# A change to a kernel

A Trainium2 kernel in Tile. Each change is traced through the code before it is run; then its result is given, and at the end why.

## The inputs

From the reference program:

~~~python
D_MODEL = 1024
BATCH = 1
SEQ = 2048
DEPTH = 1
DEC_BATCH = 1
DEC_SEQ = 64
PAST_LEN = 128
CHUNK = 64
D_CONV = D_MODEL // 2
CONV_W = 3
D_RWKV = D_MODEL // 2
HEAD_SIZE = 64
N_HEADS = D_RWKV // HEAD_SIZE
D_DECAY_LORA = 64
D_AAA_LORA = 64
D_GATE_LORA = 128
LN_X_EPS = 64e-5
D_FF = ((8 * D_MODEL // 3 + 255) // 256) * 256
RMS_EPS = 1e-6
OFF_CONV_X = 0
OFF_CONV_B = D_CONV
OFF_CONV_C = 2 * D_CONV
OFF_RWKV = 3 * D_CONV
RWKV_COLS = 3 * D_RWKV + D_DECAY_LORA + D_AAA_LORA + D_GATE_LORA
OFF_GATE = OFF_RWKV + RWKV_COLS
IN_COLS = OFF_GATE + 2 * D_MODEL
R_R = 0
R_K = D_RWKV
R_V = 2 * D_RWKV
R_W = 3 * D_RWKV
R_A = R_W + D_DECAY_LORA
R_G = R_A + D_AAA_LORA
kernel_name = "hybrid_conv_rwkv7_streaming_step"
_drawn_inputs = setup_inputs
def setup_inputs(seed: int = 0) -> dict:
    key = jax.random.key(seed)
    ks = jax.random.split(key, 32)
    nrm = lambda i, shape, s: jax.random.normal(ks[i], shape, jnp.float32) * s
    L = DEPTH
    return {
        "x_prompt": nrm(0, (BATCH, SEQ, D_MODEL), 1.0),
        "x_sample": nrm(1, (DEC_BATCH, DEC_SEQ, D_MODEL), 1.0),
        "state_conv": nrm(2, (L, DEC_BATCH, CONV_W - 1, D_CONV), 1.0),
        "state_shift": nrm(3, (L, DEC_BATCH, RWKV_COLS), 1.0),
        "state_wkv": nrm(4, (L, DEC_BATCH, N_HEADS, HEAD_SIZE, HEAD_SIZE), 0.3),
        "norm_mix_pre": 1.0 + nrm(5, (L, D_MODEL), 0.05),
        "norm_mix_post": 1.0 + nrm(6, (L, D_MODEL), 0.05),
        "w_in": nrm(7, (L, D_MODEL, IN_COLS), D_MODEL ** -0.5),
        "mu_shift": jax.random.uniform(ks[8], (L, RWKV_COLS), jnp.float32, 0.1, 0.9),
        "conv_w": nrm(9, (L, CONV_W, D_CONV), CONV_W ** -0.5),
        "w_decay0": nrm(10, (L, D_RWKV), 0.5) - 0.5,
        "w_decay2": nrm(11, (L, D_DECAY_LORA, D_RWKV), 0.1),
        "a0": nrm(12, (L, D_RWKV), 0.1),
        "a2": nrm(13, (L, D_AAA_LORA, D_RWKV), 0.5 * D_AAA_LORA ** -0.5),
        "g2": nrm(14, (L, D_GATE_LORA, D_RWKV), D_GATE_LORA ** -0.5),
        "k_k": 0.85 + nrm(15, (L, D_RWKV), 0.05),
        "k_a": 1.0 + nrm(16, (L, D_RWKV), 0.05),
        "r_k": nrm(17, (L, N_HEADS, HEAD_SIZE), 0.1),
        "ln_x_w": 1.0 + nrm(18, (L, D_RWKV), 0.05),
        "ln_x_b": nrm(19, (L, D_RWKV), 0.01),
        "w_conv_out": nrm(20, (L, D_CONV, D_MODEL), D_CONV ** -0.5),
        "w_rwkv_out": nrm(21, (L, D_RWKV, D_MODEL), D_RWKV ** -0.5),
        "w_o": nrm(22, (L, D_MODEL, D_MODEL), D_MODEL ** -0.5),
        "norm_ffn_pre": 1.0 + nrm(23, (L, D_MODEL), 0.05),
        "norm_ffn_post": 1.0 + nrm(24, (L, D_MODEL), 0.05),
        "w_ffn_up": nrm(25, (L, D_MODEL, 2 * D_FF), D_MODEL ** -0.5),
        "w_ffn_down": nrm(26, (L, D_FF, D_MODEL), D_FF ** -0.5),
    }
def setup_inputs(seed=0):
    import zlib
    import numpy as np
    out = dict(_drawn_inputs(seed))
    spreads = {}
    factors = {'k_k': 17.843, 'ln_x_w': 3.225, 'ln_x_b': 26.8}
    for name, (base, spread) in spreads.items():
        noise = np.random.default_rng([zlib.crc32(name.encode()), seed]).standard_normal(out[name].shape)
        drawn = base * np.exp(spread * noise) if base else spread * noise
        out[name] = __import__('jax').numpy.asarray(drawn.astype(out[name].dtype))
    for name, factor in factors.items():
        out[name] = (out[name] * factor).astype(out[name].dtype)
    return out
~~~

## The kernel

This version passes the check below. Parts that the changes do not touch are left out, as marked.

~~~python
import math
from contextlib import ExitStack
import numpy as np
import concourse.bass as bass
import concourse.tile as tile
from concourse import mybir
F32 = mybir.dt.float32
F32R = mybir.dt.float32r
BF16 = mybir.dt.bfloat16
AF = mybir.ActivationFunctionType
ALU = mybir.AluOpType
AX = mybir.AxisListType
P = 128
D = 1024
SEQ = 2048
DEC = 64
T = SEQ + DEC
# ... lines 18 to 20 left out
HS = 64
CH = 64
RC = 1792
DFF = 2816
KT = D // P
NF = DFF // P
EPS = 1e-6
# ... lines 28 to 33 stand in the diff
    return [(q * NQ, NB), (q * NQ + NB, NB)]
def segments(t0, n):
    if t0 + n <= SEQ:
        return [(0, n, False)]
    return [(0, SEQ - t0, False), (SEQ - t0, DEC, True)]
CONSTS, CPACK = {}, 0
for _n, _w in (("g_mpre", 8), ("g_mpost", 8), ("g_fpre", 8), ("g_fpost", 8), ("mu", 14), ("cw", 12), ("w0", 4), ("a0", 4),
               ("k_k", 4), ("k_a", 4), ("r_k", 4), ("lnw", 4), ("lnb", 4), ("ident", 128), ("bones", 128), ("amask", 128)):
    CONSTS[_n] = (CPACK, _w)
    CPACK += _w
class Trunk:
    def __init__(self, ctx, tc, i, o):
        self.tc, self.nc, self.i, self.o = tc, tc.nc, i, o
        self.const = ctx.enter_context(tc.tile_pool(name="const", bufs=1))
        self.wp = ctx.enter_context(tc.tile_pool(name="wp", bufs=2))
# ... lines 49 to 52 left out
    def load_consts(self):
# ... lines 54 to 61 left out
        self.bones_r = self.const.tile([P, P], F32R, name="bones_r")
        nc.vector.tensor_copy(out=self.bones_r, in_=self.bones)
        self.eps = self.const.tile([P, 1], F32, name="eps")
        nc.vector.memset(self.eps, EPS)
        self.epsx = self.const.tile([P, 1], F32, name="epsx")
# ... lines 67 to 73 stand in the diff
        self.cv_s = d.tile([4, P, T], F32, name="cv_s")
        self.yr_s = d.tile([4, P, T], F32, name="yr_s")
        self.x1_s = d.tile([KT, P, T], F32, name="x1_s")
    def mm(self, out, lhsT, rhs, **kw):
        n = 1
        for d in rhs.shape[1:]:
            n *= d
        self.t += n * (1 if rhs.dtype == F32R else 4) / 2400 + 0.005
        self.nc.tensor.matmul(out, lhsT, rhs, **kw)
# ... lines 83 to 85 left out
    def weights(self, src, kt=KT):
        nc = self.nc
        raw = self.wp.tile([P, KT, P], F32, name="w_raw", bufs=2)
        hi = self.wp.tile([P, KT, P], F32R, name="w_hi", bufs=WBUFS)
        lo = self.wp.tile([P, KT, P], F32R, name="w_lo", bufs=WBUFS)
        nc.sync.dma_start(out=raw[:, :kt], in_=src)
        nc.scalar.copy(out=hi[:, :kt], in_=raw[:, :kt])
        nc.vector.tensor_tensor(out=lo[:, :kt], in0=raw[:, :kt], in1=hi[:, :kt].bitcast(F32), op=ALU.subtract)
        return hi, lo
    def mm3(self, ps, w, r, kts, rk0=0, first=True, last=True):
        mm = self.mm
        n = len(kts)
        for j, k in enumerate(kts):
            wh, wl = w[0][:, k, :], w[1][:, k, :]
            rh, rl = r[rk0 + j] if isinstance(r, list) else (r[0][:, rk0 + j, :], r[1][:, rk0 + j, :])
            mm(ps, wh, rh, start=first and j == 0, stop=False)
            mm(ps, wh, rl, start=False, stop=False)
            mm(ps, wl, rh, start=False, stop=last and j == n - 1)
    def mmps(self):
        return self.psum.tile([P, 512], F32, name="mm", bufs=self.mmbufs)
    def rstd(self, pool, acc, n):
        nc = self.nc
        ps = self.mmps()
        self.mm(ps[:, :n], self.ones, acc[:, :n], start=True, stop=True)
        rs = pool.tile([P, NB], F32, name="rs", bufs=2)
        nc.scalar.activation(out=rs[:, :n], in_=ps[:, :n], func=AF.Sqrt, bias=self.eps[:, 0:1], scale=1.0 / D)
        nc.vector.reciprocal(out=rs[:, :n], in_=rs[:, :n])
        return rs
    def square_add(self, pool, acc, x, n, j):
        nc = self.nc
        if j == 0:
            nc.scalar.activation(out=acc[:, :n], in_=x, func=AF.Square)
        else:
            sq = pool.tile([P, NB], F32, name="hf", bufs=2)
            nc.scalar.activation(out=sq[:, :n], in_=x, func=AF.Square)
            nc.vector.tensor_tensor(out=acc[:, :n], in0=acc[:, :n], in1=sq[:, :n], op=ALU.add)
    def split(self, hi, lo, x, eng=None):
        nc = self.nc
        nc.scalar.copy(out=hi, in_=x)
        (eng or nc.vector).tensor_tensor(out=lo, in0=x, in1=hi.bitcast(F32), op=ALU.subtract)
    def xload(self, pool, src, k, t0, n):
        x = pool.tile([P, 2, NB], F32, name="x", bufs=3)
        self.nc.sync.dma_start(out=x[:, :, :n], in_=src[k:k + 2, :, t0:t0 + n].rearrange("k p t -> p k t"))
        return x[:, 0, :n], x[:, 1, :n]
    def sums(self, pool, src, t0, n):
        acc = pool.tile([P, NB], F32, name="acc", bufs=2)
        for k in range(0, KT, 2):
            for j, x in enumerate(self.xload(pool, src, k, t0, n)):
                self.square_add(pool, acc, x, n, k + j)
        return acc
    def apply(self, pool, src, t0, n, g, rs):
        nc = self.nc
        h = []
        for k in range(0, KT, 2):
            for j, x in enumerate(self.xload(pool, src, k, t0, n)):
                hi = pool.tile([P, NB], F32R, name="h_hi", bufs=self.hbufs)
                lo = pool.tile([P, NB], F32R, name="h_lo", bufs=self.hbufs)
                hf = pool.tile([P, NB], F32, name="hf", bufs=2)
                nc.vector.scalar_tensor_tensor(out=hf[:, :n], in0=x, scalar=g[:, k + j:k + j + 1], in1=rs[:, :n],
                                               op0=ALU.mult, op1=ALU.mult)
                self.split(hi[:, :n], lo[:, :n], hf[:, :n])
                h.append((hi[:, :n], lo[:, :n]))
        return h
    def proj_sums(self, q):
        return [self.sums(self.pa, self.i["x"], t0, n) for t0, n in halves(q)]
    def proj_rstd(self, q, acc):
        return [self.rstd(self.pa, a, n) for a, (t0, n) in zip(acc, halves(q))]
    def proj_apply(self, q, j, rs):
        t0, n = halves(q)[j]
        return self.apply(self.pa, self.i["x"], t0, n, self.g_mpre, rs)
    def phase_a_setup(self, pool):
        nc = self.nc
        self.pa = pool
        self.pr_hist = pool.tile([P, 14], F32, name="pr_hist", bufs=1)
        nc.vector.memset(self.pr_hist, 0.0)
        self.u_hist = pool.tile([P, 4, 2], F32, name="u_hist", bufs=1)
        nc.vector.memset(self.u_hist, 0.0)
        self.pr_hist_s = pool.tile([P, 14], F32, name="pr_hist_s", bufs=1)
        nc.sync.dma_start(out=self.pr_hist_s, in_=self.i["state_shift"])
# ... lines 165 to 173 stand in the diff
        yield
        self.mm3(ps[:, :n], w, h, range(KT // 2, KT), rk0=KT // 2, first=False)
        return ps
# ... lines 177 to 182 stand in the diff
        for b, (s0, sn, sample) in enumerate(segments(t0, n)):
            hist = self.pr_hist_s if sample else self.pr_hist
            b += s0
            nc.gpsimd.tensor_copy(out=pr[:, b:b + 1], in_=hist[:, c:c + 1])
            nc.scalar.copy(out=pr[:, b + 1:b + 1 + sn], in_=ps[:, s0:s0 + sn])
            nc.gpsimd.tensor_copy(out=hist[:, c:c + 1], in_=pr[:, b + sn:b + sn + 1])
            d = pool.tile([P, NB], F32, name="prd", bufs=2)
            nc.gpsimd.tensor_tensor(out=d[:, :sn], in0=pr[:, b:b + sn], in1=pr[:, b + 1:b + 1 + sn], op=ALU.subtract)
# ... lines 191 to 221 stand in the diff
                self.lora_in[nm] = self.two_parts(nm, f, n)
# ... lines 223 to 267 stand in the diff
        nc = self.nc
        st = self.wp.tile([P, KT, P], F32R, name="w_hi", bufs=WBUFS)
        g = self.wp.tile([P, KT, P], F32R, name="w_lo", bufs=WBUFS)
        raw = self.wp.tile([P, KT, P], F32, name="w_raw", bufs=2)
        nc.sync.dma_start(out=raw, in_=self.i["wa2"])
        nc.scalar.copy(out=st, in_=raw)
        nc.vector.tensor_tensor(out=st[64:128], in0=raw[64:128], in1=st[64:128].bitcast(F32), op=ALU.subtract)
        raw = self.wp.tile([P, KT, P], F32, name="w_raw", bufs=2)
        nc.sync.dma_start(out=raw[:, 0:4], in_=self.i["g2"])
        nc.scalar.copy(out=g[:, 0:4], in_=raw[:, 0:4])
        nc.vector.tensor_tensor(out=g[:, 4:8], in0=raw[:, 0:4], in1=g[:, 0:4].bitcast(F32), op=ALU.subtract)
        return st, g
    def lora_unit(self, q, j, w):
# ... lines 281 to 288 stand in the diff
                    self.mm(ps[:, :n], g[:, c, :], hi[:, :n], start=True, stop=False)
                    self.mm(ps[:, :n], g[:, c, :], lo[:, :n], start=False, stop=False)
                    self.mm(ps[:, :n], g[:, 4 + c, :], hi[:, :n], start=False, stop=True)
# ... lines 292 to 321 stand in the diff
            y = pool.tile([P, NB], F32, name="prd", bufs=2)
            for b, (s0, sn, sample) in enumerate(segments(t0, n)):
                b = s0 + 2 * b
                ys = y[:, s0:s0 + sn]
                nc.scalar.activation(out=ys, in_=u[:, b:b + sn], func=AF.Copy, scale=self.cw[:, c, 0:1])
                for tap in (1, 2):
                    nc.vector.scalar_tensor_tensor(out=ys, in0=u[:, b + tap:b + tap + sn], scalar=self.cw[:, c, tap:tap + 1],
                                                   in1=ys, op0=ALU.mult, op1=ALU.add)
            nc.vector.tensor_tensor(out=y[:, :n], in0=ps[:, :n], in1=y[:, :n], op=ALU.mult)
            self.store(self.cv_s[c, :, t0:t0 + n], y[:, :n])
    def gate_unit(self, q, j, c, w, h):
        pool, nc = self.pa, self.nc
        t0, n = halves(q)[j]
        ps = yield from self.project(w, h, n)
        g = pool.tile([P, NB], F32, name="psv", bufs=4)
        nc.scalar.activation(out=g[:, :n], in_=ps[:, :n], func=AF.Sigmoid)
        nc.scalar.dma_start(out=self.gt_s[c, :, t0:t0 + n], in_=g[:, :n])
# ... lines 339 to 403 stand in the diff
        nc.sync.dma_start(out=self.o["shift_sample"], in_=self.pr_hist_s)
        nc.sync.dma_start(out=self.o["conv_prompt"], in_=self.u_hist)
        nc.sync.dma_start(out=self.o["conv_sample"], in_=self.u_hist_s)
    def scan_setup(self, pool):
        nc = self.nc
        self.sp = pool
# ... lines 410 to 417 stand in the diff
        self.cur = 0
    def tr(self):
        return self.psum.tile([P, 4, P], F32, name="tr", bufs=1)
    def pu(self):
        return self.psum.tile([P, 8, CH], F32, name="pu", bufs=1)
    def scan_prep(self, grp):
        nc, pool = self.nc, self.sp
        off, nch = grp["off"], grp["nch"]
        n = nch * CH
        def big(name, bufs=1):
# ... lines 428 to 432 left out
        sg = load("sg", self.sg_s)
        v = load("v", self.v_s)
        ks = pool.tile([P, 12, n], F32, name="kbk", bufs=1)
        nc.sync.dma_start(out=ks, in_=self.ks_s[:, :, off:off + n].rearrange("c p t -> p c t"))
        ks = ks.rearrange("p (c s) t -> p c s t", s=3)
        kk, b_, kf = ks[:, :, 0], ks[:, :, 1], ks[:, :, 2]
        r = load("r", self.r_s)
        yield 5
        nc.vector.tensor_tensor_scan(out=sg.rearrange("p c t -> p (c t)"),
                                     data0=self.smask[:, 0:4 * nch].rearrange("p c t -> p (c t)"),
                                     data1=sg.rearrange("p c t -> p (c t)"), initial=0.0, op0=ALU.mult, op1=ALU.add)
        ep = pool.tile([P, 4 * nch, CH + 1], F32, name="ep", bufs=1)
        nc.gpsimd.memset(ep[:, :, 0:1], 1.0)
        nc.scalar.activation(out=ep[:, :, 1:CH + 1], in_=sg.rearrange("p c (j t) -> p (c j) t", t=CH), func=AF.Exp, scale=-KAPPA)
        en = sg
        nc.scalar.activation(out=en, in_=sg, func=AF.Exp, scale=KAPPA)
        vt = self.tr()
# ... lines 450 to 452 left out
        for c in range(nch):
            uv = pool.tile([P, 4, P], F32, name="uv", bufs=4)
            nc.scalar.copy(out=uv[64:128], in_=vt[c * CH:c * CH + CH])
            uvs.append(uv)
        yield 1
        epv = ep.rearrange("p (c j) t -> p c j t", j=nch)
        asc = self.dram.tile([nch * 16, CH // 2, CH // 2], F32, name="asc", bufs=2)
        chunks = grp["chunks"] = []
        for c in range(nch):
            t0 = c * CH
            uv = uvs[c]
            ar = pool.tile([P, 4, P], F32, name="ar", bufs=4)
# ... lines 465 to 475 stand in the diff
            aa = pool.tile([P, 8, CH], F32, name="aa", bufs=2)
            aq = pool.tile([P, 8, CH], F32, name="aq", bufs=4)
# ... lines 478 to 485 stand in the diff
                yield 1.5
            z = self.tr()
            for p in range(4):
                self.transpose(z[:, p, :], bk[:, p, :], self.ident)
            bkt = pool.tile([P, 4, P], F32, name="bkt", bufs=4)
            nc.scalar.copy(out=bkt, in_=z)
            cc = pool.tile([P, 4], F32, name="cc", bufs=4)
            nc.gpsimd.tensor_copy(out=cc, in_=epv[:, :, c, CH])
            for b in range(2):
                s0 = (c * 2 + b) * 8
                nc.sync.dma_start(out=asc[s0:s0 + 8].rearrange("s u t -> u s t"),
                                  in_=aa[32 * b:32 * b + 32, :, 32 * b:32 * b + 32])
            pu = self.pu()
            for s in range(8):
                self.mm(pu[0:64, s, :], aa[64:128, s, :], uv[64:128, s // 2, (s % 2) * 64:(s % 2) * 64 + 64], start=True, stop=True)
            nc.scalar.copy(out=uv[0:64], in_=pu[0:64].rearrange("t (p h) i -> t p (h i)", h=2))
            chunks.append(dict(uv=uv, ar=ar, aa=aa, aq=aq, bkt=bkt, cc=cc))
            yield 1
        ns = nch * 16
        np_ = 4 * ns
        al = pool.tile([P, 32, 32], F32, name="al", bufs=1)
        for j in range(4):
            nc.sync.dma_start(out=al[j * ns:(j + 1) * ns], in_=asc)
        ti = pool.tile([P, 8, 32], F32, name="ti", bufs=1)
        nc.sync.dma_start(out=ti[0:np_], in_=self.i["eye" if nch == 2 else "eye1"])
# ... lines 511 to 517 stand in the diff
            nc.vector.tensor_tensor(out=ti[0:np_, :, u + 1:32], in0=ti[0:np_, :, u + 1:32], in1=tv, op=ALU.add)
            if u % 4 == 3:
                yield 1.2
        ttsc = self.dram.tile([nch * 16, 32, 32], F32, name="ttsc", bufs=2)
        for j in range(4):
            nc.sync.dma_start(out=ttsc[:, 8 * j:8 * j + 8, :], in_=ti[j * ns:(j + 1) * ns])
        for c in range(nch):
            s0, s1 = c * 16, c * 16 + 8
            tinv = pool.tile([P, 8, CH], F32, name="tinv", bufs=4)
            nc.sync.dma_start(out=tinv[0:32, :, 0:32], in_=ttsc[s0:s0 + 8].rearrange("s u t -> u s t"))
# ... lines 528 to 531 left out
        yield 8
        for c in range(nch):
# ... lines 534 to 536 left out
            yield 1
            pu = self.pu()
            for s in range(8):
                self.mm(pu[0:32, s, 0:32], aa[0:32, s, 32:64], d1[:, s, :], start=True, stop=True)
            nc.scalar.copy(out=tinv[64:96, :, 32:64], in_=pu[0:32, :, 0:32])
            yield 1
            pu = self.pu()
            for s in range(8):
                self.mm(pu[0:32, s, 0:32], tinv[64:96, s, 32:64], tinv[64:96, s, 0:32], start=True, stop=True)
            nc.scalar.copy(out=tinv[0:32, :, 32:64], in_=pu[0:32, :, 0:32])
    def scan_chain(self, grp):
        nc, pool = self.nc, self.sp
        off, nch = grp["off"], grp["nch"]
        n = nch * CH
        if off == SEQ:
            self.state_store("wkv_prompt")
            s = self.st[self.cur]
            for h in range(2):
                b = slice(64 * h, 64 * h + 64)
# ... lines 556 to 558 left out
        nc.sync.dma_start(out=g, in_=self.g_s[:, :, off:off + n].rearrange("c p t -> p c t"))
        bv = pool.tile([P, 4, n], F32, name="bv", bufs=1)
        nc.sync.dma_start(out=bv, in_=self.bv_s[:, :, off:off + n].rearrange("c p t -> p c t"))
        for c, ck in enumerate(grp["chunks"]):
            s_old, s_new = self.st[self.cur], self.st[1 - self.cur]
            self.cur = 1 - self.cur
            ar, aq, uv, bkt, tinv, cc = ck["ar"], ck["aq"], ck["uv"], ck["bkt"], ck["tinv"], ck["cc"]
# ... lines 566 to 572 stand in the diff
            for s in range(8):
                self.mm(pu[0:64, s, :], tinv[0:64, s, :], gs[:, s // 2, (s % 2) * 64:(s % 2) * 64 + 64], start=True, stop=True)
            nc.scalar.copy(out=uv[0:64], in_=pu[0:64].rearrange("t (p h) i -> t p (h i)", h=2))
            yield 1
            sp = self.psum.tile([P, 4, P], F32, name="sps", bufs=1)
            for p in range(4):
                self.mm(sp[:, p, :], bkt[:, p, :], uv[:, p, :], start=True, stop=True)
            tmp = pool.tile([P, 4, 64], F32, name="stmp", bufs=1)
            for h in range(2):
                b = slice(64 * h, 64 * h + 64)
                nc.vector.tensor_tensor(out=tmp[b], in0=sp[b, :, b], in1=s_old[b, :, b], op=ALU.add)
            for h in range(2):
                b = slice(64 * h, 64 * h + 64)
                nc.vector.tensor_tensor(out=s_new[b, :, b], in0=tmp[b], in1=cc[b, :].unsqueeze(2).broadcast_to([64, 4, 64]), op=ALU.mult)
            for s in range(8):
                self.mm(gy[64:128, s // 2, (s % 2) * 64:(s % 2) * 64 + 64], aq[:, s, :],
                        uv[:, s // 2, (s % 2) * 64:(s % 2) * 64 + 64], start=False, stop=s == 7, skip_group_check=True)
            nc.scalar.copy(out=yt[c * CH:(c + 1) * CH], in_=gy[64:128])
            yield 2
# ... lines 592 to 595 left out
        nc.vector.tensor_reduce(out=s1[0:n], in_=y3, axis=AX.X, op=ALU.add)
        nc.vector.scalar_tensor_tensor(out=y3, in0=s1[0:n].unsqueeze(2).broadcast_to([n, 8, HS]), scalar=-1.0 / HS, in1=y3,
                                       op0=ALU.mult, op1=ALU.add)
        sq = pool.tile([P, 8, HS], F32, name="ysq", bufs=1)
        nc.scalar.activation(out=sq[0:n], in_=y3, func=AF.Square)
        yield 2
        s2 = pool.tile([P, 8], F32, name="s2", bufs=1)
        nc.vector.tensor_reduce(out=s2[0:n], in_=sq[0:n], axis=AX.X, op=ALU.add)
        nc.scalar.activation(out=s2[0:n], in_=s2[0:n], func=AF.Sqrt, bias=self.epsx[0:n, 0:1], scale=1.0 / HS)
        yield 2
        nc.vector.reciprocal(out=s2[0:n], in_=s2[0:n])
        nc.vector.tensor_tensor(out=y3, in0=y3, in1=s2[0:n].unsqueeze(2).broadcast_to([n, 8, HS]), op=ALU.mult)
        yield 2
        z = self.tr()
        for p in range(4):
            self.transpose(z[:, p, 0:n], yt[0:n, p, :], self.ident[0:n, 0:n])
        yr = pool.tile([P, 4, n], F32, name="ysq", bufs=1)
        for p in range(4):
            nc.scalar.activation(out=yr[:, p], in_=z[:, p, 0:n], func=AF.Identity, scale=self.lnw[:, p:p + 1], bias=self.lnb[:, p:p + 1])
        nc.gpsimd.tensor_tensor(out=yr, in0=yr, in1=bv, op=ALU.add)
        nc.gpsimd.tensor_tensor(out=yr, in0=yr, in1=g, op=ALU.mult)
        nc.sync.dma_start(out=self.yr_s[:, :, off:off + n].rearrange("c p t -> p c t"), in_=yr)
    def state_store(self, name):
        s = self.st[self.cur]
        for h in range(2):
            b = slice(64 * h, 64 * h + 64)
            self.nc.sync.dma_start(out=self.o[name][b], in_=s[b, :, b])
    def phase_a(self):
        groups = [dict(off=t, nch=2) for t in range(0, SEQ, 2 * CH)] + [dict(off=SEQ, nch=1)]
        done = {"prep": 0, "chain": 0}
        def prep():
            for m, grp in enumerate(groups):
                while self.ready < grp["off"] + grp["nch"] * CH or done["chain"] < m - 1:
                    yield 1
                yield from self.scan_prep(grp)
                done["prep"] += 1
        def chain():
            for m, grp in enumerate(groups):
                while done["prep"] <= m:
                    yield 1
                yield from self.scan_chain(grp)
# ... lines 637 to 639 left out
        more = True
        while more or streams:
# ... lines 642 to 654 left out
    def merge_load(self, q, pool):
        nc = self.nc
        src = []
        for t0, n in halves(q):
            parts = []
            for nm, scr in (("cv", self.cv_s), ("yr", self.yr_s)):
                f = pool.tile([P, 4, NB], F32, name="mf", bufs=2)
                nc.sync.dma_start(out=f[:, :, :n], in_=scr[:, :, t0:t0 + n].rearrange("c p t -> p c t"))
                hi = pool.tile([P, 4, n], F32R, name=nm + "_hi", bufs=3)
                lo = pool.tile([P, 4, n], F32R, name=nm + "_lo", bufs=3)
                self.split(hi, lo, f[:, :, :n])
                parts.append((hi, lo))
            src.append(parts)
        return src
    def merge(self, q, pool, src, at):
        nc = self.nc
        hv = halves(q)
        ms = [(pool.tile([P, KT, n], F32R, name="m_hi", bufs=2), pool.tile([P, KT, n], F32R, name="m_lo", bufs=2)) for _, n in hv]
        for d in range(KT):
# ... lines 674 to 676 left out
            for (t0, n), (cv, yr), m in zip(hv, src, ms):
                pa = self.mmps()
                self.mm3(pa[:, :n], w, cv, range(0, 4))
                pb = self.mmps()
                self.mm3(pb[:, :n], w, yr, range(4, 8))
                ga = pool.tile([P, NB], F32, name="ga", bufs=4)
                gb = pool.tile([P, NB], F32, name="gb", bufs=4)
                nc.sync.dma_start(out=ga[:, :n], in_=self.gt_s[d, :, t0:t0 + n])
                nc.sync.dma_start(out=gb[:, :n], in_=self.gt_s[8 + d, :, t0:t0 + n])
                nc.vector.tensor_tensor(out=ga[:, :n], in0=ga[:, :n], in1=pa[:, :n], op=ALU.mult)
                nc.vector.tensor_tensor(out=gb[:, :n], in0=gb[:, :n], in1=pb[:, :n], op=ALU.mult)
                nc.gpsimd.tensor_tensor(out=ga[:, :n], in0=ga[:, :n], in1=gb[:, :n], op=ALU.add)
                self.split(m[0][:, d, :], m[1][:, d, :], ga[:, :n])
        return ms
    def merge_out(self, q, pool, ms):
        nc = self.nc
        hv = halves(q)
        os = [pool.tile([P, KT, n], F32, name="o", bufs=2) for _, n in hv]
        accs = [pool.tile([P, NB], F32, name="acc2", bufs=2) for _ in hv]
        for d in range(KT):
            w = self.weights(self.i["w_o"][d])
            for (t0, n), m, o, acc in zip(hv, ms, os, accs):
                ps = self.mmps()
                self.mm3(ps[:, :n], w, m, range(KT))
                nc.scalar.copy(out=o[:, d, :], in_=ps[:, :n])
                self.square_add(pool, acc, o[:, d, :], n, d)
        return lambda: self.residual(pool, q, os, accs, self.i["x"], self.g_mpost, self.x1_s)
    def residual(self, pool, q, os, accs, src, g, dst):
        nc = self.nc
        for (t0, n), o, acc in zip(halves(q), os, accs):
            rs = self.rstd(pool, acc, n)
            for d in range(KT):
                x = pool.tile([P, NB], F32, name="xr", bufs=4)
                nc.sync.dma_start(out=x[:, :n], in_=src[d, :, t0:t0 + n])
                nc.vector.scalar_tensor_tensor(out=o[:, d, :], in0=o[:, d, :], scalar=g[:, d:d + 1], in1=rs[:, :n],
                                               op0=ALU.mult, op1=ALU.mult)
                nc.vector.tensor_tensor(out=x[:, :n], in0=x[:, :n], in1=o[:, d, :], op=ALU.add)
# ... lines 714 to 716 left out
    def ffn_rstd(self, q, pool, acc):
        return [self.rstd(pool, a, n) for a, (t0, n) in zip(acc, halves(q))]
    def ffn_apply(self, q, pool, rs):
        return [self.apply(pool, self.x1_s, t0, n, self.g_fpre, r) for r, (t0, n) in zip(rs, halves(q))]
    def ffn_up(self, q, pool, hs, at):
        nc = self.nc
        hv = halves(q)
        acts = [(pool.tile([P, NF, n], F32R, name="a_hi", bufs=2), pool.tile([P, NF, n], F32R, name="a_lo", bufs=2)) for _, n in hv]
        for f in range(NF):
# ... lines 726 to 729 left out
            for (t0, n), h in zip(hv, hs):
                ps = self.mmps()
                self.mm3(ps[:, :n], wg, h, range(KT))
                e = pool.tile([P, NB], F32, name="e", bufs=2)
                s = pool.tile([P, NB], F32, name="s", bufs=2)
                nc.scalar.activation(out=e[:, :n], in_=ps[:, :n], func=AF.Sigmoid)
                nc.vector.tensor_tensor(out=s[:, :n], in0=ps[:, :n], in1=e[:, :n], op=ALU.mult)
                es.append(s)
            wv = self.weights(self.i["w_up"][NF + f])
            for (t0, n), h, s, ac in zip(hv, hs, es, acts):
                ps = self.mmps()
                self.mm3(ps[:, :n], wv, h, range(KT))
                nc.vector.tensor_tensor(out=s[:, :n], in0=ps[:, :n], in1=s[:, :n], op=ALU.mult)
                self.split(ac[0][:, f, :], ac[1][:, f, :], s[:, :n], nc.gpsimd)
        return acts
    def ffn_down(self, q, pool, acts):
        nc = self.nc
        hv = halves(q)
        os = [pool.tile([P, KT, n], F32, name="o", bufs=2) for _, n in hv]
        accs = [pool.tile([P, NB], F32, name="acc2", bufs=2) for _ in hv]
        for d in range(KT):
            pss = [self.mmps() for _ in hv]
            for k0 in range(0, NF, KT):
                kn = min(KT, NF - k0)
                w = self.weights(self.i["w_down"][d, :, k0:k0 + kn, :], kn)
                for (t0, n), ac, ps in zip(hv, acts, pss):
                    self.mm3(ps[:, :n], w, ac, range(kn), rk0=k0, first=k0 == 0, last=k0 + kn == NF)
            for (t0, n), o, acc, ps in zip(hv, os, accs, pss):
                nc.scalar.copy(out=o[:, d, :], in_=ps[:, :n])
                self.square_add(pool, acc, o[:, d, :], n, d)
        return lambda: self.residual(pool, q, os, accs, self.x1_s, self.g_fpost, self.o["y"])
def trunk(tc, i, o):
    with ExitStack() as ctx:
# ... lines 763 to 765 left out
        with pool("psum", space=bass.MemoryType.PSUM) as k.psum, pool("pa") as pa, pool("scan") as sp:
            k.mmbufs = 3
            k.phase_a_setup(pa)
# ... lines 769 to 771 left out
        with pool("psum2", space=bass.MemoryType.PSUM) as k.psum, pool("ph") as ph:
            k.mmbufs, k.hbufs = 8, 16
            st = {}
            with pool("pb") as pb:
                at = {}
                st["src"] = k.merge_load(0, pb)
                for q in range(4):
# ... lines 779 to 781 left out
                    else:
                        acc = k.ffn_sums(0, ph)
                    at = {1: k.merge_out(q, pb, ms)}
                rs = k.ffn_rstd(0, ph, acc)
                at[1]()
            with pool("pc") as pc:
                hs = k.ffn_apply(0, ph, rs)
                at = {}
                for q in range(4):
                    if q < 3:
                        def sums(q=q):
                            st["acc"] = k.ffn_sums(q + 1, ph)
                        def rstd(q=q):
                            st["rs"] = k.ffn_rstd(q + 1, ph, st["acc"])
                        at[NF - 10], at[NF - 3] = sums, rstd
                    acts = k.ffn_up(q, pc, hs, at)
                    if q < 3:
                        hs = k.ffn_apply(q + 1, ph, st["rs"])
                    at = {1: k.ffn_down(q, pc, acts)}
                at[1]()
OUTS = {
    "y": (KT, P, T),
# ... lines 804 to 810 left out
def lay_in(inputs):
    a = {k: np.asarray(v) for k, v in inputs.items()}
    r = {}
    def cols(v, n):
        return v.reshape(n, P).T
# ... lines 816 to 819 left out
    r["x"] = x.T.reshape(KT, P, T)
    e = np.eye(P, dtype=np.float32)
    bones = np.kron(np.eye(2), np.ones((64, 64))).astype(np.float32)
    tau, t = np.arange(P)[:, None] % CH, np.arange(P)[None, :]
    amask = np.where(t < CH, tau < t, tau <= t - CH).astype(np.float32)
    r["cpack"] = np.concatenate(
        [cols(a[n][0], KT) for n in ("norm_mix_pre", "norm_mix_post", "norm_ffn_pre", "norm_ffn_post")]
        + [cols(a["mu_shift"][0], 14), a["conv_w"][0].reshape(3, 4, P).transpose(2, 1, 0).reshape(P, 12)]
        + [cols(a[n][0].reshape(-1), 4) for n in ("w_decay0", "a0", "k_k", "k_a", "r_k", "ln_x_w", "ln_x_b")]
# ... lines 829 to 843 left out
def lay_out(r):
    y = r["y"].reshape(D, T).T
    def conv(v):
        return np.ascontiguousarray(v.transpose(2, 1, 0).reshape(1, 1, 2, DC))
    def shift(v):
        return np.ascontiguousarray(v.T.reshape(1, 1, RC))
# ... lines 850 to 865 left out
~~~

## The check

Each version is built for the chip and then run in the instruction-level simulator with its race detector on. The run must end, and the outputs must be finite and agree with the reference within bounds. A version can fail by a data race, a semaphore race, a deadlock, NaN or inf, wrong values, a read of memory that it has not written, or a refusal by the build. The simulator fills memory that was never written with NaN and refuses most reads of bytes that still belong to an earlier tile. Tile gives a tile its slot at its first write; tiles of one tag take their slots in the order in which the code first writes them, while other ready work may be reordered; a deadlock over slots is found when the kernel is built. The race detector takes semaphore waits and drains, with what follows from them, as order. Queue order serves between TensorE's matmuls and transposes, except in the row-tile case below; on another engine it does not order a compute instruction's write after an earlier compute instruction's read, whatever the distance. It also counts as data races, when nothing orders them, two engines on one PSUM bank and 32-partition quadrant, reads included; two matmuls from different row tiles of one tiling mode into one bank and quadrant; and two Pool instructions in which different Q7 cores both read or both write the same 16 partitions, the cores being counted from each operand's start partition. A wait on an engine's compute instruction covers its earlier compute instructions. Most reads of SBUF or PSUM bytes last written under another tensor's name are refused, padding included.

## Change 1, to the kernel above

~~~diff
--- before.py
+++ after.py
@@ -28,6 +28,7 @@
 LNX_EPS = 64e-5
 KAPPA = math.exp(-0.5)
 WBUFS = 3
+MIX = ([0] * 12, [1] * 12, [1] * 12, [0] * 12)
 NB = T // 8
 NQ = 2 * NB
 def halves(q):
@@ -67,7 +68,9 @@
         nc.vector.memset(self.epsx, LNX_EPS)
     def scratch(self):
         d = self.dram
-        for nm in ("sg", "a", "g", "r", "v", "bv"):
+        self.lo_s = d.tile([12, P, T], F32, name="lo_s")
+        self.sg_s, self.a_s, self.g_s = self.lo_s[0:4], self.lo_s[4:8], self.lo_s[8:12]
+        for nm in ("r", "v", "bv"):
             setattr(self, nm + "_s", d.tile([4, P, T], F32, name=nm + "_s"))
         self.ks_s = d.tile([12, P, T], F32, name="ks_s")
         self.gt_s = d.tile([16, P, T], F32, name="gt_s")
@@ -165,9 +168,9 @@
         self.u_hist_s = pool.tile([P, 4, 2], F32, name="u_hist_s", bufs=1)
         nc.sync.dma_start(out=self.u_hist_s, in_=self.i["state_conv"])
         self.hbufs = 19
-        self.later, self.older = [], []
+        self.later, self.parts = [], 0
         self.ready = 0
-        self.lora_in, self.conv_x, self.conv_u, self.kf, self.bn = {}, {}, {}, {}, {0: None, 1: None}
+        self.lora_in, self.conv_u, self.kf, self.bn = {}, {}, {}, {}
     def project(self, w, h, n):
         ps = self.mmps()
         self.mm3(ps[:, :n], w, h, range(0, KT // 2), last=False)
@@ -177,6 +180,10 @@
     def rwkv_unit(self, q, j, c, w, h):
         pool, nc = self.pa, self.nc
         t0, n = halves(q)[j]
+        m = c % 4
+        if 4 <= c < 8:
+            a = pool.tile([P, NB], F32, name="ka", bufs=2)[:, :n]
+            nc.sync.dma_start(out=a, in_=self.a_s[m, :, t0:t0 + n])
         ps = yield from self.project(w, h, n)
         x = pool.tile([P, NB], F32, name="psv", bufs=4)
         pr = pool.tile([P, NB + 2], F32, name="pr", bufs=2)
@@ -191,31 +198,32 @@
             nc.vector.scalar_tensor_tensor(out=x[:, s0:s0 + sn], in0=d[:, :sn], scalar=self.mu[:, c:c + 1],
                                            in1=pr[:, b + 1:b + 1 + sn], op0=ALU.mult, op1=ALU.add)
         x = x[:, :n]
-        m = c % 4
         if c < 4:
             self.store(self.r_s[m, :, t0:t0 + n], x)
             rk = pool.tile([P, NB], F32, name="prd", bufs=2)
             nc.vector.scalar_tensor_tensor(out=rk[:, :n], in0=x, scalar=self.r_k[:, m:m + 1], in1=self.kf[j],
                                            op0=ALU.mult, op1=ALU.mult)
-            parts = self.two_parts("p0", rk, n)
-            self.later.append(lambda: self.bonus(j, n, parts))
+            parts = self.head_parts(rk, n)
+            self.defer(lambda: self.bonus(j, m, n, parts), 2)
         elif c < 8:
-            a = pool.tile([P, NB], F32, name="p3", bufs=1)[:, :n]
-            nc.sync.dma_start(out=a, in_=self.a_s[m, :, t0:t0 + n])
+            ks = pool.tile([P, 3, NB], F32, name="ks", bufs=4)[:, :, :n]
             sq = pool.tile([P, NB], F32, name="prd", bufs=2)
             nc.scalar.activation(out=sq[:, :n], in_=x, func=AF.Square, scale=self.k_k[:, m:m + 1])
-            parts = self.two_parts("p0", sq, n)
-            self.later.append(lambda: self.keys(j, m, t0, n, x, a, parts))
+            parts = self.head_parts(sq, n)
+            kf = ks[:, 2]
+            nc.vector.tensor_scalar(out=kf, in0=a, scalar1=-1.0, scalar2=self.k_a[:, m:m + 1], op0=ALU.add, op1=ALU.mult)
+            nc.vector.scalar_tensor_tensor(out=kf, in0=kf, scalar=1.0, in1=x, op0=ALU.add, op1=ALU.mult)
+            self.kf[j] = kf
+            self.defer(lambda: self.keys(m, t0, n, x, a, ks, parts), 2)
         elif c < 12:
-            while self.bn[j] is None:
+            self.store(self.v_s[m, :, t0:t0 + n], x)
+            while (m, j) not in self.bn:
                 self.run_later()
-            self.store(self.v_s[m, :, t0:t0 + n], x)
-            bv = self.bn[j]
+            bv = self.bn.pop((m, j))
             nc.vector.tensor_tensor(out=bv, in0=bv, in1=x, op=ALU.mult)
-            self.bn[j] = None
             self.store(self.bv_s[m, :, t0:t0 + n], bv, (lambda: setattr(self, "ready", t0 + n)) if c == 11 else None)
         elif c == 12:
-            for nm, r0, fn in (("p0", 0, AF.Tanh), ("p2", 64, AF.Copy)):
+            for nm, r0, fn in ((0, 0, AF.Tanh), (2, 64, AF.Copy)):
                 f = pool.tile([P, NB], F32, name="prd", bufs=2)
                 for o0 in (0, 64):
                     nc.scalar.activation(out=f[o0:o0 + 64, :n], in_=x[r0:r0 + 64], func=fn)
@@ -223,45 +231,48 @@
         else:
             f = pool.tile([P, NB], F32, name="prd", bufs=2)
             nc.scalar.activation(out=f[:, :n], in_=x, func=AF.Sigmoid)
-            self.lora_in["p4"] = self.two_parts("p4", f, n)
+            self.lora_in[4] = self.two_parts(4, f, n)
+    def head_parts(self, f, n):
+        self.parts = (self.parts + 2) % 6
+        return self.two_parts(self.parts, f, n)
     def head_sums(self, parts, n):
         ps = self.mmps()
         self.mm(ps[:, :n], self.bones_r, parts[0][:, :n], start=True, stop=False)
         self.mm(ps[:, :n], self.bones_r, parts[1][:, :n], start=False, stop=True)
         return ps[:, :n]
-    def bonus(self, j, n, parts):
+    def bonus(self, j, m, n, parts):
         ps = self.head_sums(parts, n)
-        bn = self.pa.tile([P, NB + 4], F32, name="u", bufs=2)[:, :n]
+        bn = self.pa.tile([P, NB], F32, name="bn", bufs=4)[:, :n]
         self.nc.scalar.copy(out=bn, in_=ps)
-        self.bn[j] = bn
-    def keys(self, j, m, t0, n, k, a, parts):
+        self.bn[m, j] = bn
+    def keys(self, m, t0, n, k, a, ks, parts):
         pool, nc = self.pa, self.nc
         ps = self.head_sums(parts, n)
-        inv = pool.tile([P, NB], F32, name="p2", bufs=1)[:, :n]
+        inv = pool.tile([P, NB], F32, name="hf", bufs=2)[:, :n]
         nc.scalar.activation(out=inv, in_=ps, func=AF.Sqrt)
         nc.vector.tensor_scalar(out=inv, in0=inv, scalar1=1e-12, scalar2=None, op0=ALU.max)
         nc.vector.reciprocal(out=inv, in_=inv)
-        ks = pool.tile([P, 3, NB], F32, name="ks", bufs=2)[:, :, :n]
-        kk, b, kf = ks[:, 0], ks[:, 1], ks[:, 2]
-        nc.vector.scalar_tensor_tensor(out=kk, in0=k, scalar=self.k_k[:, m:m + 1], in1=inv, op0=ALU.mult, op1=ALU.mult)
-        nc.vector.tensor_tensor(out=b, in0=kk, in1=a, op=ALU.mult)
-        nc.vector.tensor_scalar(out=a, in0=a, scalar1=-1.0, scalar2=self.k_a[:, m:m + 1], op0=ALU.add, op1=ALU.mult)
-        nc.vector.scalar_tensor_tensor(out=kf, in0=a, scalar=1.0, in1=k, op0=ALU.add, op1=ALU.mult)
+        nc.vector.scalar_tensor_tensor(out=ks[:, 0], in0=k, scalar=self.k_k[:, m:m + 1], in1=inv, op0=ALU.mult, op1=ALU.mult)
+        nc.vector.tensor_tensor(out=ks[:, 1], in0=ks[:, 0], in1=a, op=ALU.mult)
         self.store(self.ks_s[3 * m:3 * m + 3, :, t0:t0 + n].rearrange("s p t -> p s t"), ks)
-        self.kf[j] = kf
+    def defer(self, fn, units):
+        self.later.append([units, fn])
     def store(self, dst, src, then=None):
         def go():
             self.nc.sync.dma_start(out=dst, in_=src)
             if then:
                 then()
-        self.later.append(go)
+        self.defer(go, 1)
     def run_later(self):
-        work, self.older, self.later = self.older, self.later, []
-        for f in work:
-            f()
-    def two_parts(self, nm, f, n):
-        hi = self.pa.tile([P, NB], F32R, name=nm, bufs=1)
-        lo = self.pa.tile([P, NB], F32R, name="p%d" % (int(nm[1]) + 1), bufs=1)
+        work, self.later = self.later, []
+        for u, f in work:
+            if u:
+                self.later.append([u - 1, f])
+            else:
+                f()
+    def two_parts(self, m, f, n):
+        hi = self.pa.tile([P, NB], F32R, name=f"p{m}", bufs=1)
+        lo = self.pa.tile([P, NB], F32R, name=f"p{m + 1}", bufs=1)
         self.split(hi[:, :n], lo[:, :n], f[:, :n])
         return hi, lo
     def lora_weights(self):
@@ -281,8 +292,8 @@
         pool, nc = self.pa, self.nc
         t0, n = halves(q)[j]
         st, g = w
-        for m, nm in enumerate(("p0", "p2", "p4")):
-            hi, lo = self.lora_in[nm]
+        for m in range(3):
+            hi, lo = self.lora_in[2 * m]
             for c in range(4):
                 ps = self.mmps()
                 if m == 2:
@@ -292,30 +303,33 @@
                 else:
                     self.mm(ps[:, :n], st[:, 4 * m + c, :], hi[:, :n], start=True, stop=False)
                     self.mm(ps[:, :n], st[:, 4 * m + c, :], lo[:, :n], start=False, stop=True)
-                o = pool.tile([P, NB], F32, name="psv", bufs=4)
+                k = 4 * m + c
+                if k % 3 == 0:
+                    o = pool.tile([P, 3, NB], F32, name="ks", bufs=4)[:, :, :n]
                 if m == 2:
-                    nc.scalar.copy(out=o[:, :n], in_=ps[:, :n])
+                    nc.scalar.copy(out=o[:, k % 3], in_=ps[:, :n])
                 else:
                     b = self.a0 if m else self.w0
-                    nc.scalar.activation(out=o[:, :n], in_=ps[:, :n], func=AF.Sigmoid, bias=b[:, c:c + 1])
-                nc.scalar.dma_start(out=(self.sg_s, self.a_s, self.g_s)[m][c, :, t0:t0 + n], in_=o[:, :n])
+                    nc.scalar.activation(out=o[:, k % 3], in_=ps[:, :n], func=AF.Sigmoid, bias=b[:, c:c + 1])
+                if k % 3 == 2:
+                    nc.scalar.dma_start(out=self.lo_s[k - 2:k + 1, :, t0:t0 + n].rearrange("s p t -> p s t"), in_=o)
             yield
     def conv_unit(self, q, j, c, what, w, h):
         pool, nc = self.pa, self.nc
         t0, n = halves(q)[j]
         ps = yield from self.project(w, h, n)
         if what == 0:
-            xi = pool.tile([P, NB], F32, name="xi", bufs=2)
-            nc.scalar.copy(out=xi[:, :n], in_=ps[:, :n])
-            self.conv_x[j] = xi
+            u = self.conv_u[j] = pool.tile([P, NB + 4], F32, name="u", bufs=2)
+            for b, (s0, sn, sample) in enumerate(segments(t0, n)):
+                b = s0 + 2 * b
+                nc.scalar.copy(out=u[:, b + 2:b + 2 + sn], in_=ps[:, s0:s0 + sn])
         elif what == 1:
-            u, xi = pool.tile([P, NB + 4], F32, name="u", bufs=2), self.conv_x[j]
-            self.conv_u[j] = u
+            u = self.conv_u[j]
             for b, (s0, sn, sample) in enumerate(segments(t0, n)):
                 hist = self.u_hist_s if sample else self.u_hist
                 b = s0 + 2 * b
                 nc.gpsimd.tensor_copy(out=u[:, b:b + 2], in_=hist[:, c, :])
-                nc.vector.tensor_tensor(out=u[:, b + 2:b + 2 + sn], in0=ps[:, s0:s0 + sn], in1=xi[:, s0:s0 + sn], op=ALU.mult)
+                nc.vector.tensor_tensor(out=u[:, b + 2:b + 2 + sn], in0=ps[:, s0:s0 + sn], in1=u[:, b + 2:b + 2 + sn], op=ALU.mult)
                 nc.gpsimd.tensor_copy(out=hist[:, c, :], in_=u[:, b + sn:b + sn + 2])
         else:
             u = self.conv_u[j]
@@ -339,65 +353,68 @@
     def projections(self):
         def win(c):
             return lambda: self.weights(self.i["w_in"][c])
-        jobs = []
+        flat, first = [], []
         for q in range(4):
-            part = [(win(24), lambda j, w, h, q=q: self.rwkv_unit(q, j, 12, w, h)),
-                    (win(25), lambda j, w, h, q=q: self.rwkv_unit(q, j, 13, w, h)),
-                    (self.lora_weights, lambda j, w, h, q=q: self.lora_unit(q, j, w))]
-            part += [(win(12 + c), lambda j, w, h, q=q, c=c: self.rwkv_unit(q, j, c, w, h))
-                     for m in range(4) for c in (4 + m, m, 8 + m)]
-            jobs.append((q, part))
-        for q in range(4):
-            part = []
+            first.append(len(flat))
+            flat += [(win(24), lambda j, w, h, q=q: self.rwkv_unit(q, j, 12, w, h)),
+                     (win(25), lambda j, w, h, q=q: self.rwkv_unit(q, j, 13, w, h)),
+                     (self.lora_weights, lambda j, w, h, q=q: self.lora_unit(q, j, w))]
+            rw = [(win(12 + c), lambda j, w, h, q=q, c=c: self.rwkv_unit(q, j, c, w, h))
+                  for c in (4, 0, 5, 8, 1, 6, 9, 2, 7, 10, 3, 11)]
+            ot = []
             for c in range(4):
                 for what, col in ((0, c), (1, 8 + c), (2, 4 + c)):
-                    part.append((win(col), lambda j, w, h, q=q, c=c, what=what: self.conv_unit(q, j, c, what, w, h)))
-            part += [(win(26 + c), lambda j, w, h, q=q, c=c: self.gate_unit(q, j, c, w, h)) for c in range(16)]
-            jobs.append((q, part))
-        flat = [(b, i, ld, un) for b, (q, part) in enumerate(jobs) for i, (ld, un) in enumerate(part)]
+                    ot.append((win(col), lambda j, w, h, q=q, c=c, what=what: self.conv_unit(q, j, c, what, w, h)))
+            ot += [(win(26 + c), lambda j, w, h, q=q, c=c: self.gate_unit(q, j, c, w, h)) for c in range(16)]
+            ot = ot[12:] + ot[:12]
+            for k, u in enumerate(rw):
+                flat.append(u)
+                flat += [ot.pop(0) for _ in range(MIX[q][k])]
+            flat += ot
         loaded = {}
         def need(k):
             for m in range(k, min(k + 2, len(flat))):
                 if m not in loaded:
-                    loaded[m] = flat[m][2]()
+                    loaded[m] = flat[m][0]()
         acc = self.proj_sums(0)
         need(0)
         rs = self.proj_rstd(0, acc)
         hs = [self.proj_apply(0, j, rs[j]) for j in range(2)]
         yield
-        pos = 0
+        pos, q = 0, 0
         while pos < len(flat):
-            b, i = flat[pos][:2]
-            size = len(jobs[b][1])
-            if b < 4 and i == 0:
+            if q < 4 and pos == first[q]:
                 for m in range(3):
                     need(pos + m)
                 for j in range(2):
                     for m in range(3):
-                        yield from flat[pos + m][3](j, loaded[pos + m], hs[j])
+                        yield from flat[pos + m][1](j, loaded[pos + m], hs[j])
                         yield
                 need(pos + 3)
-                pos += 3
+                pos, q = pos + 3, q + 1
                 continue
-            last = b + 1 == len(jobs)
-            if i == size - 5 and not last:
-                acc = self.proj_sums(jobs[b + 1][0])
-            if i == size - 4 and not last:
-                rs = self.proj_rstd(jobs[b + 1][0], acc)
-            if i == size - 3 and not last:
-                nxt = [self.proj_apply(jobs[b + 1][0], 0, rs[0])]
-            step = 2 if i == size - 2 else 1
+            left = (first[q] if q < 4 else len(flat)) - pos
+            if q < 4:
+                if left == 5:
+                    acc = self.proj_sums(q)
+                elif left == 4:
+                    rs = self.proj_rstd(q, acc)
+                elif left == 3:
+                    nxt = [self.proj_apply(q, 0, rs[0])]
+            step = 2 if left == 2 else 1
             for j in range(2):
                 for m in range(step):
                     need(pos + m)
-                    yield from flat[pos + m][3](j, loaded[pos + m], hs[j])
+                    yield from flat[pos + m][1](j, loaded[pos + m], hs[j])
                     self.run_later()
                     yield
-                if step == 2 and j == 0 and not last:
-                    nxt.append(self.proj_apply(jobs[b + 1][0], 1, rs[1]))
+                if step == 2 and j == 0 and q < 4:
+                    nxt.append(self.proj_apply(q, 1, rs[1]))
             pos += step
-            if step == 2 and b + 1 < len(jobs):
+            if step == 2 and q < 4:
                 hs = nxt
+        while self.later:
+            self.run_later()
     def states_out(self):
         nc = self.nc
         nc.sync.dma_start(out=self.o["shift_prompt"], in_=self.pr_hist)
@@ -410,8 +427,6 @@
         self.smask = pool.tile([P, 8, CH], BF16, name="smask", bufs=1)
         nc.vector.memset(self.smask, 1.0)
         nc.vector.memset(self.smask[:, :, 0:1], 0.0)
-        self.bar = pool.tile([P, 4, 2, P], F32, name="bar", bufs=1)
-        nc.gpsimd.memset(self.bar, 0.0)
         self.st = [pool.tile([P, 4, P], F32, name=f"st{j}", bufs=1) for j in range(2)]
         for t in self.st:
             nc.gpsimd.memset(t, 0.0)
@@ -465,11 +480,7 @@
             nc.vector.scalar_tensor_tensor(out=ar[:, :, 0:CH], in0=kk[:, :, t0:t0 + CH], scalar=-1.0, in1=epv[:, :, c, 0:CH],
                                            op0=ALU.mult, op1=ALU.mult)
             nc.vector.tensor_tensor(out=ar[:, :, CH:P], in0=r[:, :, t0:t0 + CH], in1=epv[:, :, c, 1:CH + 1], op=ALU.mult)
-            bar = self.bar
-            nc.vector.tensor_copy(out=bar[0:64, :, 0, :], in_=ar[0:64])
-            nc.scalar.copy(out=bar[64:128, :, 1, :], in_=ar[64:128])
-            yield 1
-            bk = pool.tile([P, 4, P], F32, name="bk", bufs=1)
+            bk = pool.tile([P, 4, P], F32, name="v", bufs=1)
             nc.vector.tensor_tensor(out=bk[:, :, 0:CH], in0=b_[:, :, t0:t0 + CH], in1=en[:, :, t0:t0 + CH], op=ALU.mult)
             nc.vector.tensor_tensor(out=bk[:, :, CH:P], in0=kf[:, :, t0:t0 + CH], in1=en[:, :, t0:t0 + CH], op=ALU.mult)
             yield 2
@@ -478,8 +489,9 @@
             for h in range(2):
                 pa = self.psum.tile([P, 4, P], F32, name="pa", bufs=1)
                 for j in range(2):
-                    p = 2 * h + j
-                    self.mm(pa[:, 2 * j:2 * j + 2, :], bk[:, p, :], bar[:, p], start=True, stop=True)
+                    for b in range(2):
+                        p, rows = 2 * h + j, slice(64 * b, 64 * b + 64)
+                        self.mm(pa[:, 2 * j + b, :], bk[rows, p, :], ar[rows, p, :], start=True, stop=True)
                 for t, s0 in ((aa, 0), (aq, CH)):
                     nc.vector.tensor_tensor(out=t[:, 4 * h:4 * h + 4, :], in0=pa[:, :, s0:s0 + CH],
                                             in1=self.amask[:, s0:s0 + CH].unsqueeze(1).broadcast_to([P, 4, CH]), op=ALU.mult)
@@ -511,7 +523,7 @@
         yield 6
         for u in range(31):
             m = 31 - u
-            tm = pool.tile([P, 8, 31], F32, name="tm", bufs=2)
+            tm = pool.tile([P, 8, 31], F32, name="tm", bufs=1)
             tv = tm[0:np_, :, 0:m]
             nc.vector.tensor_tensor(out=tv, in0=al[0:np_, u, u + 1:32].unsqueeze(1).broadcast_to([np_, 8, m]),
                                     in1=ti[0:np_, :, u:u + 1].broadcast_to([np_, 8, m]), op=ALU.mult)
@@ -566,7 +578,7 @@
             gy = self.psum.tile([P, 4, P], F32, name="gy", bufs=1)
             for p in range(4):
                 self.mm(gy[:, p, :], ar[:, p, :], s_old[:, p, :], start=p == 0, stop=False, skip_group_check=True)
-            gs = pool.tile([64, 4, P], F32, name="gs", bufs=1)
+            gs = pool.tile([64, 4, P], F32, name="ysq", bufs=1)
             nc.vector.tensor_tensor(out=gs, in0=gy[0:64], in1=uv[0:64], op=ALU.add)
             yield 1
             pu = self.pu()
~~~

### Trace

1. The hunks, in order.
- `MIX`: the number of other units placed after each rwkv unit.
- `scratch`: `sg_s`, `a_s`, `g_s` become slices of one DRAM tile `lo_s` [12, P, T].
- `phase_a_setup`: counter `parts`; `bn` becomes a dict keyed by (m, j).
- `rwkv_unit` head: the load of `a` moves ahead of the projection, new tag `ka`, bufs 2.
- `rwkv_unit` body: `ks` (bufs 4) is allocated here, `kf` is computed at once, `keys` and `bonus` are deferred by 2.
- Helpers: `head_parts` rotates tags p0 to p5; new tag `bn`, bufs 4; `inv` moves to `hf`; `defer` counts down.
- `lora_unit`: outputs packed three to a `ks` tile and stored to `lo_s`.
- `conv_unit`: `xi` is removed, the product is formed in place in `u`.
- `projections`: one flat list per quarter, order 4, 0, 5, 8, 1, 6, 9, 2, 7, 10, 3, 11, and a final flush.
- `scan_setup`, `scan_prep`: `bar` and its copies are removed; `bk` takes tag `v`.
- `pa` matmuls: two K=128 matmuls become four K=64 matmuls in the PSUM tile `pa`.
- `tm` drops to bufs 1; `gs` takes tag `ysq`.

2. `lo_s`. With `k = 4 * m + c`, rows 0 to 3 are sg, 4 to 7 are a, 8 to 11 are g, matching the slices. Stores fire at k = 2, 5, 8, 11, each after `o[:, 0]`, `o[:, 1]`, `o[:, 2]` are written. Both halves of `lora_unit` are traced before the unit c=4 loads `a_s[m]`, so the read has a writer under the same tile.

3. The countdown. `defer(fn, 2)` in unit t goes 2 to 1 at the end of t, 1 to 0 at t+1, and runs at the end of t+2. A store runs at the end of t+1. Quarter 0 has MIX 0: t0 = (c4, j0), t1 = (c4, j1), t2 = (c0, j0), t3 = (c0, j1), t4 = (c5, j0), t5 = (c5, j1), t6 = (c8, j0).

4. Can a slot be wanted while its last reader is still untraced?
- Parts: t0 takes p2, t1 p4, t2 p0, t3 p2. `keys` of t0 reads p2 at the end of t2, before t3. t4 takes p4, read at the end of t3. t5 takes p0, read by `bonus` at the end of t4.
- `ka`: t0 and t1 hold both slots until the ends of t2 and t3; the next load is at t4.
- `psv`: x of t0 is free after t2, x of t1 and t2 after t3, so t4 finds a slot among 4.
- `ks`: the c4 pair is last used at the ends of t3 and t4, the c5 pair by c1 at t8 and t9; c6 allocates at t10. At most 4 are live.
- `bn`: (0,0) is made at the end of t4 and stored at the end of t7; (1,0) is made at the end of t10.
With MIX 1 the gate units only add `run_later` calls between these. No cycle appears.

5. `kf` and `bn` pairing. c0 follows c4, c1 follows c5 with c8 between, which leaves `self.kf` alone; c2 and c3 likewise follow c6 and c7. At the last trip c11, j0 comes two units after c3, j0, so `(3, 0)` is missing and `while (m, j) not in self.bn: self.run_later()` produces it in one call. `kf = ((a - 1) * k_a + 1) * x` is the old formula, and `a` is now left unmodified for `ks[:, 1]`.

6. Quarter boundary. `ot = ot[12:] + ot[:12]` puts the conv units last, so `left` 3, 2, 1 are `what` 0, 1, 2 of c=3. The store of y for j=1 is still pending and holds one `prd` slot through the lora units, which call no `run_later`. There `d` is dead once x is formed, and each `f` is dead after `two_parts`, so the other slot suffices. After quarter 3, `while self.later` empties the list.

7. `conv_unit`. In the last half, t0 = 1848, segments are (0, 200) and (200, 64). `what` 0 writes u[2:202] and u[204:268]; `what` 1 writes u[0:2] and u[202:204]. The taps read up to column 267 of 268, all written under `u`.

8. Shared tags in the scan. The load of `v` and its readers are in lines left out; the printed lines show `vt` and the `uv` copies ahead of `bk`, and `bk` is [P, 4, 128], equal to [P, 4, n] at n = 128. `gs` is dead after the `tinv` matmuls, before `sq` and then `yr` take `ysq`. Each `tm` is consumed by the add that follows it, so one slot serves.

9. Space. Added per partition: `ka` 2112, `bn` 4224, `ks` 6336, in all 12672 bytes. Removed: `xi` 2112, `bar` 4096, `bk` 2048, `gs` 2048, `tm` 992, in all 11296. The net is about 1.4 KiB more; the total cannot be formed from the printed lines.

10. The values of the new `pa` matmuls. `bar[:, p, b]` held `ar` on rows 64b to 64b+63 and zero elsewhere, so the old product equals `bk[rows, p]` transposed times `ar[rows, p]`. Each new matmul has `start=True, stop=True` on its own 128 columns and nothing accumulates. Both operands start at the same partition. The arithmetic is unchanged.

11. The bank of those matmuls. `pa` is [P, 4, P] fp32, 4 × 128 × 4 = 2048 bytes per partition, one bank. For h = 0:
- j0, b0: rows 0 to 63, columns 0 to 127.
- j0, b1: rows 64 to 127, columns 128 to 255.
- j1, b0: rows 0 to 63, columns 256 to 383.
- j1, b1: rows 64 to 127, columns 384 to 511.
The stationary operand has 128 columns, so every matmul writes all four quadrants. The Trainium skill, "TensorE: Matmul & The Clock Gate", takes the row tile from the partition where the operands start and has different row groups run concurrently. These are row tiles 0 and 64 of one tiling mode.

12. Does anything order b0 before b1? They are neighbours on TensorE with no `yield` and no other engine's instruction between them. They read the same finished tiles `bk` and `ar` and write disjoint columns, so b1 has no data dependency on b0, and the wait for the `pa` slot precedes the first of the four. That leaves queue order, which the check does not accept across row tiles. The Trainium skill, "PSUM — Partial Sum Buffer", states that different row tiles cannot access one bank at the same time, that software must synchronise them, and that a different address in the same bank and quadrant still collides. The removed `bar` kept each matmul on all 128 rows, and that protection went with it.

13. Weighing. Steps 2 to 8 show no slot cycle, unwritten read or changed value. A refusal for space is possible but not shown. The pair in steps 11 and 12 occurs on every schedule, first in group 0, chunk 0, h = 0, once `ready` reaches 264. The forecast is a PSUM bank conflict on `pa`, reported as a data race.

Verdict before the run: it fails with a data race (chance of passing: 6 in 100).

### Result

The version failed with a data race.

~~~text
PsumBankConflict: PSUM bank conflict (core 0): PE WRITE(pa_1902) and the earlier PE WRITE(pa_1902) both use PSUM bank 4, partitions 0-31, and nothing orders them: the earlier instruction is PE instruction #851 and engine PE is only synchronized with PE instructions through #814. PSUM collision: two Tensor Engine matmuls from different row tiles (stationary operands at SBUF partitions 0 and 64, tiling mode 64x128) write the same PSUM bank quadrant (partitions 0-127 and 0-127) without ordering. The PE array runs different row tiles of one tiling mode concurrently; on trn2 this is NRT error 1004 (PSUM_COLLISION) at 4 or more fp32 columns per matmul and silently wrong sums at 1-2 columns.
Prior Instruction I-1903 :  PE Matmult wait:S[DVE_49]>=203 out=[dt.float32@pa_1902_set:[[512, 128], [1, 128]]] in=[dt.float32@ar_1866_set:[[512, 64], [1, 128]], dt.float32@v_1869_set:[[512, 64], [1, 128]]] start_tensor_calc=True stop_tensor_calc=True tile_size=(64, 128) tile_position=(0, 0) 
Current Instruction I-1904 :  PE Matmult out=[dt.float32@pa_1902_set+128:[[512, 128], [1, 128]]] in=[dt.float32@ar_1866_set+32768:[[512, 64], [1, 128]], dt.float32@v_1869_set+32768:[[512, 64], [1, 128]]] start_tensor_calc=True stop_tensor_calc=True tile_size=(64, 128) tile_position=(64, 0) 
~~~

## Trying a fix

Steps 11 and 12 found it: I-1903 (`tile_position=(0, 0)`) and I-1904 (`(64, 0)`, no wait) both write `pa_1902`, bank 4. A repair needs one row tile per `pa` tile. The tags' bufs fill all eight banks, so the loop is regrouped by row tile.

~~~diff
--- before.py
+++ after.py
@@ -489,10 +489,9 @@
             for h in range(2):
                 pa = self.psum.tile([P, 4, P], F32, name="pa", bufs=1)
-                for j in range(2):
-                    for b in range(2):
-                        p, rows = 2 * h + j, slice(64 * b, 64 * b + 64)
-                        self.mm(pa[:, 2 * j + b, :], bk[rows, p, :], ar[rows, p, :], start=True, stop=True)
+                rows = slice(64 * h, 64 * h + 64)
+                for p in range(4):
+                    self.mm(pa[:, p, :], bk[rows, p, :], ar[rows, p, :], start=True, stop=True)
                 for t, s0 in ((aa, 0), (aq, CH)):
-                    nc.vector.tensor_tensor(out=t[:, 4 * h:4 * h + 4, :], in0=pa[:, :, s0:s0 + CH],
+                    nc.vector.tensor_tensor(out=t.rearrange("p (c s) t -> p c s t", s=2)[:, :, h], in0=pa[:, :, s0:s0 + CH],
                                             in1=self.amask[:, s0:s0 + CH].unsqueeze(1).broadcast_to([P, 4, CH]), op=ALU.mult)
                 yield 1.5
~~~

Each `pa` tile now gets four matmuls from one row tile. The next tile reuses the only slot, so its first matmul waits for both VectorE reads, which waited for the earlier matmuls. Block `p` of pass `h` lands in head `2 * p + h`, as before. No bytes, banks or slots are added. The remaining risks are the strided output view and a fault after group 0, chunk 0 that the first one hid. Chance of passing: 87 in 100.

The patched version passed the check.

The run confirms that no bank conflict or other fault remains in the simulator; the patched version was not run on a chip. The words "A repair needs one row tile per `pa` tile" were too strict: a semaphore wait between the matmuls of the two row tiles would order them within one tile too. The patch cures the fault: each `pa` tile takes matmuls from one row tile, and the single slot puts both VectorE reads between the two passes. It keeps the four-into-eight split without `bar` and gives up any overlap between row tiles 0 and 64 in this block.

## Why change 1 failed

The deciding rule is in the message and in the Trainium skill, "PSUM — Partial Sum Buffer": different row tiles may not use one bank at once, and software must order them. Before the change the zero-padded `bar` let each matmul span all 128 rows, where queue order serves.

A chip would be harmed too: page and message both give error 1004 at 4 or more fp32 columns, and these write 128 (not run on a chip).

The trace in hindsight. Steps 11 and 12 decided it. Step 4 has false times for `ks`: `keys` of t0 runs inside `run_later` at the end of t2, so the store it defers by 1 goes 1 to 0 at the end of t3 and runs at the end of t4. The c4 pair is therefore last used at the ends of t4 and t5, not t3 and t4; still at most 4 are live, so its conclusion stands. Step 4 is also false that with MIX 1 the gate units only add `run_later` calls: each also takes a `psv` tile. The `keys` call of c4, j0 then still runs at the end of the first gate unit, before the fifth `psv` tile is wanted in c0, j0, so no cycle appears there. In step 5 the distance of two units from c3 to c11 holds only in quarters 0 and 3; in quarters 1 and 2 a gate unit stands between, `(3, 0)` is already there and the loop makes no call. Step 1's "one flat list per quarter" is one list `flat` for all quarters, with `first` marking where each starts. Step 9's net of 1376 bytes is about 1.3 KiB, not 1.4. Step 9's doubt is settled: the build accepted the space, since the kernel reached the simulator. No slot deadlock was found at build either, as steps 4 and 6 concluded. Step 8 is wrong that the load of `v` is left out: the call `v = load("v", self.v_s)` is printed, and the body of `load` and the readers of `v` are not. The patched version differs from the failing one in the `pa` block alone, so the rest of the change passes the check in the simulator together with that block.

To carry over. When a full-height matmul on a zero-padded operand is split into matmuls on partition slices 0 to 63 and 64 to 127, compute the bank and the 32-partition quadrants of each output: disjoint columns of one PSUM bank do not separate row tiles, so where two row tiles would write the same quadrant of one bank, each needs its own bank, or a semaphore wait or a drain must order them.
